# A change to a kernel

A Trainium2 kernel in raw Bass. Each change is traced through the code before it is run; then its result is given, and at the end why.

## The inputs

From the reference program:

~~~python
D_MODEL = 1024
BATCH = 1
SEQ = 512
DEPTH = 2
N_MIXERS = 3
POOL_WINDOWS = (2, 4, 8, 16)
POOL_GROUPS = len(POOL_WINDOWS)
POOL_GROUP_DIM = D_MODEL // POOL_GROUPS
SGU_CHUNK = 128
SGU_WIDTH = D_MODEL
SGU_HEAD_DIM = 128
SGU_HEADS = SGU_WIDTH // SGU_HEAD_DIM
MLA_HEADS = 16
MLA_Q_LORA = 256
MLA_KV_LORA = 128
MLA_NOPE = 128
MLA_ROPE = 64
MLA_V = 128
ROPE_THETA = 10000.0
Q_BLOCK = 128
D_FF = 4 * D_MODEL
RMS_EPS = 1e-6
LN_EPS = 1e-5
MAX_POS_OFFSET = 4096
N_POOL_LAYERS = len(range(0, DEPTH, N_MIXERS))
N_SGU_LAYERS = len(range(1, DEPTH, N_MIXERS))
N_MLA_LAYERS = len(range(2, DEPTH, N_MIXERS))
DEPTH_2 = 1
HEAD_DIM = 64
D_ATTN = D_MODEL // 2
D_RWKV = D_MODEL - D_ATTN
N_Q_HEADS = D_ATTN // HEAD_DIM
N_KV_HEADS = max(1, N_Q_HEADS // 4)
Q_PER_KV = N_Q_HEADS // N_KV_HEADS
D_KV = N_KV_HEADS * HEAD_DIM
WINDOW = 128
BLOCK = 128
N_BUCKETS = 32
MAX_DISTANCE = 128
N_RWKV_HEADS = D_RWKV // HEAD_DIM
LORA_DECAY = 64
LORA_ICLR = 64
LORA_GATE = 128
def setup_inputs(seed=0):
    out = dict(first_inputs(seed))
    for name, value in second_inputs(seed + 1).items():
        if name != "x":
            out[name + "_2"] = value
    return out
def setup_inputs(seed=0):
    import zlib
    import numpy as np
    out = dict(_drawn_inputs(seed))
    spreads = {}
    factors = {'sgu_ln_g': 2.818,
     'sgu_ln_b': 8.0,
     'norm_mix_post_2': 3.461,
     'norm_ffn_pre_2': 3.413,
     'norm_ffn_post_2': 4.987,
     'sinks_2': 8.0,
     'ln_x_g_2': 4.145,
     'ln_x_b_2': 4.465,
     'conv_b_2': 3.446}
    for name, (base, spread) in spreads.items():
        noise = np.random.default_rng([zlib.crc32(name.encode()), seed]).standard_normal(out[name].shape)
        drawn = base * np.exp(spread * noise) if base else spread * noise
        out[name] = __import__('jax').numpy.asarray(drawn.astype(out[name].dtype))
    for name, factor in factors.items():
        out[name] = (out[name] * factor).astype(out[name].dtype)
    return out
~~~

## The kernel

This version passes the check below. Parts that the changes do not touch are left out, as marked.

~~~python
import math
from contextlib import ExitStack
import numpy as np
import concourse.bass as bass
from concourse import mybir
F32 = mybir.dt.float32
FR = mybir.dt.float32r
ACT = mybir.ActivationFunctionType
ALU = mybir.AluOpType
AX = mybir.AxisListType.X
P = 128
D = 1024
# ... lines 13 to 137 left out
        self.sem, self.n = sem, 0
# ... lines 139 to 142 left out
class Places:
    def __init__(self, nc):
# ... lines 145 to 161 left out
        def stage(to, side=None):
# ... lines 163 to 258 left out
        s.close()
        brief.close()
        self.lu = self.bonus[:, :, :].rearrange("p i t -> p (i t)")[:, 0:1024].rearrange("p (g t) -> p g t", t=32)
        self.ub, self.y = (self.gT[:, 2 * q:2 * q + 2].rearrange("p i t -> p (i t)").rearrange("p (s t) -> p s t", t=32)
                           for q in range(2))
        ring = rings(1)
        m_parts, place = stage(self)
        self.m_hi = place("m_hi", [P, DT, T], FR)
        self.m_lo = place("m_lo", [P, DT, T], FR)
        s, place_s = stage(self)
        self.o_sq = place_s("o_sq", [P, 4, 8, 64])
        self.gs = place_s("gs", [P, 2, 4, 8])
        self.oT = place_s("oT", [P, 4, T])
        s.close()
        s, place_s = stage(self)
        self.mixed = place_s("mixed", [P, DT, T])
        s.close()
        m_parts.close()
        ring.close()
        late.close()
        mixer.close()
        ring = rings(2)
        s, place = stage(self)
        self.f_hi = place("f_hi", [P, DT, T], FR)
        self.f_lo = place("f_lo", [P, DT, T], FR)
        self.u3_hi = place("u3_hi", [P, 16, T], FR)
        self.u3_lo = place("u3_lo", [P, 16, T], FR)
        self.f = place("f", [P, DT, T])
        self.conv = place("conv", [P, 4, T])
        s.close()
        s, place = stage(self)
        self.sq_f = place("sq_f", [P, DT, T])
        self.rows_out = place("rows_out", [P, 4, D])
        s.close()
        self.ident = self.cst("ident")
        self.rstd_bank = self.bank[:, 5]
        self.rT = self.ar[:, :, 1]
        self.kk = self.ar[:, :, 0]
    def ring(self, s):
        hi, lo = self.rings[0 if s < SLABS["w_out"] else 1 if s < SLABS["ffn"] else 2]
        return hi[:, s % 2], lo[:, s % 2]
    def block(self, u):
        return u // 2, 2 * (u % 2), u % 2
    def cst(self, name, k=0, n=None):
        a = CONST_AT[name] + k
        return self.const[:, a:a + (n or dict(CONSTS)[name])]
    def col(self, name, k):
        return self.vec[:, VEC_AT[name] + k:VEC_AT[name] + k + 1]
    def modv(self, layer, part, k):
        a = 54 * layer + 8 * part + k
        return self.mod[:, a:a + 1]
    def ada_slot(self, g):
        n = g % ADA_RING
        return self.ada_ring[:, n] if n < ADA_RING - 1 else self.x_rows[:, :, :].rearrange("p j (a n) -> p (j a) n", a=2)
def added(norm, k):
    if norm in ADDED_ON_POOL:
        return "pool_added", 7 * ADDED_ON_POOL.index(norm) + k
    return "dve_added", 7 * ADDED_ON_DVE.index(norm) + k
def slab_sources(t):
    def block(w, k, cols):
        return w[512 * k:512 * k + 512, cols].rearrange("(k p) n -> p k n", p=P)
    def linear(w, kslabs, groups, k0=0):
        return [[(slice(0, 512), block(w, k0 + k, slice(512 * g, 512 * g + 512)))] for g in groups for k in range(kslabs)]
    def mlp(layer):
        w1, w2 = t["mlp_w1"][layer], t["mlp_w2"][layer]
        return [x for half in range(2)
                for x in linear(w1, 2, range(4 * half, 4 * half + 4)) + linear(w2, 4, range(2), 4 * half)]
    def ffn():
        up, down = t["w_ffn_up_2"], t["w_ffn_down_2"]
        out = []
        for half in range(2):
            for i in range(8):
                for k in range(2):
                    a = 2048 * half + 256 * i
                    out.append([(slice(256 * v, 256 * v + 256), block(up, k, slice(a + DFF * v, a + DFF * v + 256)))
                                for v in range(2)])
            out += linear(down, 4, range(2), 4 * half)
        return out
    out = mlp(0) + linear(t["sgu_w_in"], 2, range(4)) + linear(t["sgu_w_out"], 2, range(2)) + mlp(1)
    out += linear(t["w_in_2"], 2, range(5)) + linear(t["w_out_2"], 2, range(2)) + ffn()
# ... lines 339 to 348 stand in the diff
    sy.wait_ge(sem("bias_spread"), 16)
    sy.dma_start(m.bias[:, :, :], bass.AP(tensor=t["bias_rows"].tensor, offset=127,
                                          ap=[[383, P], [384 * P, 8], [1, 256]])).then_inc(sem("bias_in"), 16)
def inverses_in(sy, t, m, sem):
    sy.wait_ge(sem("inverted"), MILESTONE["inverted"])
    sy.dma_start(t["inverses"].rearrange("b s t -> b (s t)"), m.y.rearrange("p s t -> p (s t)")).then_inc(sem("inverses_out"), 16)
    sy.wait_ge(sem("inverses_out"), 16)
    sy.wait_ge(sem("xt_cleared"), 1)
    for j in range(4):
        if j >= 2:
            sy.wait_ge(sem("nu_full"), 2 * j - 2)
        for q in range(4):
            a = 32 * q + 8 * j
            sy.dma_start(m.xt[32 * q:32 * q + 32, j % 2, :, 32 * q:32 * q + 32],
                         t["inverses"][a:a + 8].rearrange("g s t -> s g t")).then_inc(sem(f"xt_in{j % 2}"), 16)
def sync_program(sy, t, out, m, sem):
    sy.dma_start(m.const[:, 0:P], t["const"][:, 0:P]).then_inc(sem("ident_in"), 16)
    sy.dma_start(m.vec_rows[:, :, :], t["vecs"].rearrange("(j p) n -> p j n", p=P)).then_inc(sem("vec_in"), 16)
    for g in range(12):
        if g >= ADA_RING:
            if g - ADA_RING in ADA_ON_DVE:
                sy.wait_ge(sem("ada_step"), 8 * (ADA_ON_DVE.index(g - ADA_RING) + 1))
            else:
                sy.wait_ge(sem("ada_rowed"), ADA_ON_PE.index(g - ADA_RING) + 1)
        elif g == ADA_RING - 1:
            sy.wait_ge(sem("x_turned"), 8)
        sy.dma_start(m.ada_slot(g), t["ada_w"][0, :, 512 * g:512 * g + 512]
                     .rearrange("(k p) n -> p k n", p=P)).then_inc(sem(f"ada_in{g % ADA_RING}"), 16)
    for s, parts in enumerate(slab_sources(t)):
        if s == SLABS["w_out"]:
            blocks_in(sy, t, m, sem)
        if s >= 2:
            sy.wait_ge(sem("hi_made"), s - 1)
            sy.wait_ge(sem("lo_made"), s - 1)
        if len(parts) == 1:
            (cols, src), = parts
            for k in (0, 2):
                sy.dma_start(m.raw[:, s % 2, k:k + 2, cols], src[:, k:k + 2]).then_inc(sem(f"raw_in{s % 2}"), 16)
        else:
            for cols, src in parts:
                sy.dma_start(m.raw[:, s % 2, :, cols], src).then_inc(sem(f"raw_in{s % 2}"), 16)
        if s == SLABS["w_out"]:
            bias_in(sy, t, m, sem)
        elif s == SLABS["w_out"] + 1:
            inverses_in(sy, t, m, sem)
    for half in range(2):
        cols = slice(512 * half, 512 * half + 512)
        sy.wait_ge(sem("rows_turned_out"), 4 * half + 4)
        sy.dma_start(out[0].rearrange("(j p) n -> p j n", p=P)[:, :, cols], m.rows_out[:, :, cols]).then_inc(sem("stored"), 16)
    sy.wait_ge(sem("stored"), 32)
def tensor_program(te, t, m, sem):
    bank, ident, ones = m.bank, m.ident, m.ones
    def emptied(group, n):
        engine, count = EMPTIED[group][n]
        te.wait_ge(sem(f"{engine}_emptied"), count)
    def slab(s, group, hi, lo, first, last, before_k=None, before_n=None, weights_stationary=True, k_outer=False, after_n=None):
        w_hi, w_lo = m.ring(s)
        te.wait_ge(sem("hi_made"), s + 1)
        te.wait_ge(sem("lo_made"), s + 1)
        order = [(n, k) for k in range(4) for n in range(4)] if k_outer else [(n, k) for n in range(4) for k in range(4)]
        for n, k in order:
            tile = slice(P * n, P * n + P)
            if first and k == 0:
                before_n(n)
            if n == 0 and before_k:
                before_k(k)
            if weights_stationary:
                three = ((w_hi[:, k, tile], hi[:, k]), (w_hi[:, k, tile], lo[:, k]),
                         (w_lo[:, k, tile], hi[:, k]))
            else:
                three = ((hi[:, k, tile], w_hi[:, k]), (hi[:, k, tile], w_lo[:, k]),
                         (lo[:, k, tile], w_hi[:, k]))
            for j, (a, b) in enumerate(three):
                mm = te.matmul(bank[:, n], a, b, start=first and k == 0 and j == 0, stop=last and k == 3 and j == 2)
            if last and k == 3 and n < 3:
                mm.then_inc(sem("tile_full"), 1)
            if after_n and k == 3 and n < 3:
                after_n(n)
        mm.then_inc(sem("slab_used"), 1)
    def norm_mean(norm, total):
# ... lines 429 to 599 left out
    heads = [(hp, i, slice(64 * hp, 64 * hp + 64)) for i in range(4) for hp in range(2)]
# ... lines 601 to 627 left out
    def blocks(part):
        if part == 0:
            te.wait_ge(sem("a_decayed"), MILESTONE["a_decayed"])
        else:
            te.wait_ge(sem("blocks_copied"), 4)
        for j in (2 * part, 2 * part + 1):
            tok = slice(P * j, P * j + P)
# ... lines 635 to 639 left out
    beside = {(1, 0, 3): decays, (1, 1, 3): rates, (2, 0, 1): key_norms, (2, 0, 3): key_norms_back,
              (2, 1, 3): lambda: blocks(0), (3, 0, 1): lambda: blocks(1)}
# ... lines 642 to 660 left out
    def head4(u):
        j, i0, slot = m.block(u)
        return [(2 * hp + ii, hp, ii, i0 + ii, slice(64 * hp, 64 * hp + 64)) for ii in range(2) for hp in range(2)]
    halves = [slice(0, 64), slice(64, 128)]
# ... lines 665 to 697 left out
    def pair(name, u, stationary):
        j, i0, slot = m.block(u)
        tok = slice(P * j, P * j + P)
# ... lines 701 to 705 left out
    def rows(u):
        j, i0, slot = m.block(u)
        tok = slice(P * j, P * j + P)
# ... lines 709 to 795 left out
        before = 2 * u if c else 2 * (u - 2) + 1
# ... lines 797 to 811 left out
    def gate(part):
        b = wide("gate", part)
        for i in range(2):
            mm = te.matmul(bank[:, b + i], m.tmp[:, 1, P * (2 * part + i):P * (2 * part + i) + P], m.zT[:, 1], start=True, stop=True)
        mm.then_inc(sem("wide_full"), 1)
    def bonuses(part):
        b = wide("bonus", part)
        te.wait_ge(sem("bonus_made"), 1)
        for i in range(2):
            mm = te.matmul(bank[:, b + i], m.cst("head_ones"), m.bonus[:, 2 * part + i], start=True, stop=True)
# ... lines 822 to 921 left out
def scalar_program(se, t, m, sem):
# ... lines 923 to 1078 left out
    def blocks(part):
        se.wait_ge(sem("blocks_full"), part + 1)
        se.wait_ge(sem("k_scaled"), MILESTONE["k_scaled"])
        for q in range(4):
            rr = slice(32 * q, 32 * q + 32)
            se.activation(m.lu[rr, 16 * part:16 * part + 16].rearrange("p (b i) t -> p b i t", i=4),
                          bank[rr, 4:8].rearrange("p b (i t) -> p b i t", i=4)[:, :, :, 32 * q:32 * q + 32],
                          ACT.Copy).then_inc(sem("blocks_copied"), 1)
# ... lines 1087 to 1112 left out
    blocks(0)
    split_to(first + 7)
    blocks(1)
# ... lines 1116 to 1156 left out
        to = m.o_rows[:, j, 2 * i0:2 * i0 + 4].rearrange("p (i h) d -> p h i d", h=2)
# ... lines 1158 to 1173 left out
    for u in range(UNITS):
# ... lines 1175 to 1188 left out
        else:
            for part in range(2):
                b = wide_full("gate", part)
                se.activation(m.gT[:, 2 * part:2 * part + 2], bank[:, b:b + 2], ACT.Copy).then_inc(sem("wide_emptied_act"), 1)
# ... lines 1193 to 1267 left out
def vector_program(ve, t, m, sem):
# ... lines 1269 to 1293 left out
        before = 8 * norm + k + 1
# ... lines 1295 to 1345 left out
        return ve.scalar_tensor_tensor(out=m.gain[:, at:at + 8], in0=m.mod[:, scale_at:scale_at + 8], scalar=1.0,
                                       in1=m.vec[:, norm_at:norm_at + 8], op0=ALU.add, op1=ALU.mult)
# ... lines 1348 to 1364 left out
        ve.scalar_tensor_tensor(out=m.tmp[:, k % 2], in0=m.xT[:, k], scalar=m.gain[:, k:k + 1], in1=m.rstd_bank,
                                op0=ALU.mult, op1=ALU.mult).then_inc(sem("h_scaled"), 1)
# ... lines 1367 to 1374 left out
        ve.scalar_tensor_tensor(out=m.pooled[:, 2 * g:2 * g + 2], in0=source[:, :, 16:], scalar=1.0 / POOL_WINDOWS[g], in1=hg,
                                op0=ALU.mult, op1=ALU.subtract)
# ... lines 1377 to 1481 left out
    for hh in range(DT):
        part = slice(P * hh, P * hh + P)
        n = own.on(ve.scalar_tensor_tensor(out=m.bs[:, part], in0=bank[:, 6 + hh // 4, P * (hh % 4):P * (hh % 4) + P],
                                           scalar=m.col("sgu_ln_b", hh), in1=m.bs[:, part], op0=ALU.mult, op1=ALU.add))
# ... lines 1486 to 1501 left out
        ve.scalar_tensor_tensor(out=m.tmp[:, hh % 2].rearrange("p (n t) -> p n t", n=4),
                                in0=bank[:, 4 + hh % 2].rearrange("p (n t) -> p n t", n=4), scalar=m.col("sgu_ln_g", hh),
                                in1=m.bs[:, P * hh:P * hh + P].unsqueeze(1).broadcast_to([P, 4, P]),
                                op0=ALU.mult, op1=ALU.add).then_inc(sem("heads_mixed"), 1)
# ... lines 1506 to 1514 left out
            if g and k == 0:
                for o in range(1, 4):
                    add_square(NORM_MLP1, o, m.sq_c)
        for n in range(4):
            o = 4 * g + n
            full(s + 1, group, n)
            ve.scalar_tensor_tensor(out=m.xT[:, o], in0=bank[:, n], scalar=m.modv(1, 2, o), in1=m.xT[:, o],
                                    op0=ALU.mult, op1=ALU.add).then_inc(sem("dve_emptied"), 1)
    for o in range(4, 8):
        add_square(NORM_MLP1, o, m.sq_c)
    mlp(1, NORM_MLP1, NORM_FINAL, lambda k: m.gain[:, 24 + k:25 + k], lambda k: m.modv(1, 3, k), m.u2_hi, m.u2_lo, m.sq_d)
    inverse_and_diagonal(NORM_FINAL)
    ve.wait_ge(sem("spread"), NORM_FINAL + 1)
    for k in range(DT):
        ve.scalar_tensor_tensor(out=m.xT[:, k], in0=m.xT[:, k], scalar=m.col("final_g", k), in1=m.rstd_bank,
                                op0=ALU.mult, op1=ALU.mult).then_inc(sem("x_final"), 1)
        if k >= 2:
            add_square(NORM_PROJ, k - 1, m.sq_d)
    add_square(NORM_PROJ, 7, m.sq_d)
    inverse_and_diagonal(NORM_PROJ)
    normalise_lo(NORM_PROJ, m.xT, m.h_lo, m.h_hi, lambda k: m.col("norm_mix_pre_2", k))
    dest = proj_dest(m)
    at = VEC_AT["rwkv_shift_mix_2"]
    ve.tensor_scalar(m.one_less[:, 0:14], m.vec[:, at:at + 14], -1.0, 1.0, ALU.mult, ALU.add).then_inc(sem("mix_complement"), 1)
    at = VEC_AT["k_a_2"]
    ve.tensor_scalar(m.one_less[:, 14:18], m.vec[:, at:at + 4], -1.0, 1.0, ALU.mult, ALU.add).then_inc(sem("mix_complement"), 1)
    ve.wait_ge(sem("mix_complement"), 2)
    shifted = {"n": 0}
    def shift(place, tiles):
        for n in tiles:
            o = PROJ_TILES[place][n]
            if o >= 6:
                shifted["n"] += 1
                ve.wait_ge(sem("shift_started"), shifted["n"])
                ve.scalar_tensor_tensor(out=dest[o][:, 1:], in0=bank[:, n, 0:T - 1], scalar=m.col("rwkv_shift_mix_2", o - 6),
                                        in1=dest[o][:, 1:], op0=ALU.mult, op1=ALU.add).then_inc(sem("dve_emptied"), 1)
    def decays():
        ve.wait_ge(sem("decay_copied"), MILESTONE["decay_copied"])
        n = own.on(ve.tensor_scalar(m.cum[:, :, :], m.cum[:, :, :], -EXP_M_HALF, None, ALU.mult))
        ve.wait_ge(own.sem, n)
        for i in range(4):
            ve.tensor_tensor_scan(m.cum[:, i], m.cst("chunk_start"), m.cum[:, i], 0.0, ALU.mult, ALU.add).then_inc(sem("cum_made"), 1)
    spread_inv = m.bT[:, :, :].rearrange("p j (i d) -> p j i d", i=4)
    rows2 = m.inv_rows[:, :, :, :].rearrange("p j i h -> p (j i h)")
    def keys_scaled():
        emptied(GROUPS["proj"] + 1, 1)
        for i in range(4):
            ins = ve.tensor_scalar(m.kk[:, i], m.kkT[:, i], m.col("k_k_2", i), None, ALU.mult)
        ins.then_inc(sem("keys_scaled"), 1)
    def key_norms():
        ve.wait_ge(sem("key_norms_rooted"), MILESTONE["key_norms_rooted"])
        n = own.on(ve.tensor_scalar(rows2, rows2, 1e-12, None, ALU.max))
        ve.wait_ge(own.sem, n)
        n = own.on(ve.reciprocal(rows2, rows2))
        ve.wait_ge(own.sem, n)
        ve.tensor_copy(spread_inv.rearrange("p j i (h d) -> p (j i h) d", h=2),
                       rows2.unsqueeze(2).broadcast_to([P, 32, 64])).then_inc(sem("key_norms_spread"), 1)
        ve.wait_ge(sem("key_norms_turned"), MILESTONE["key_norms_turned"])
        ve.tensor_tensor(m.kk, m.kk, bank[:, 4:8], ALU.mult).then_inc(sem("kk_normed"), 1)
    def keys_decayed():
        kk4, cum4 = (a.rearrange("p i (c s) -> p i c s", s=64) for a in (m.kk, m.cum[:, :, :]))
        ve.wait_ge(sem("kk_normed"), MILESTONE["kk_normed"])
        ve.wait_ge(sem("rates_copied"), MILESTONE["rates_copied"])
        n = own.on(ve.tensor_tensor(m.bT[:, :, :], m.kk, m.gT[:, :, :], ALU.mult))
        ve.wait_ge(own.sem, n)
        ve.wait_ge(sem("exps_made"), 2)
        ve.tensor_tensor(m.bT[:, :, :], m.bT[:, :, :], m.en[:, :, :], ALU.mult)
        for i in range(4):
            ins = ve.tensor_tensor(kk4[:, i, :, 1:], kk4[:, i, :, 1:], cum4[:, i, :, 0:63], ALU.mult)
        ins.then_inc(sem("a_decayed"), 1)
    def keys():
        ve.wait_ge(sem("key_norms_rooted"), MILESTONE["key_norms_rooted"])
        for i in range(4):
            n = own.on(ve.tensor_scalar(m.bonus[:, i], m.gT[:, i], m.col("k_a_2", i), m.one_less[:, 14 + i:15 + i], ALU.mult, ALU.add))
        ve.wait_ge(own.sem, n)
        ve.tensor_tensor(m.kkT[:, :, :], m.kkT[:, :, :], m.bonus[:, :, :], ALU.mult).then_inc(sem("k_scaled"), 1)
    def r_decayed():
        for i in range(4):
            ve.wait_ge(sem("dve_emptied"), EMPTIED[GROUPS["proj"] + 3][i][1])
            ins = ve.tensor_tensor(m.rT[:, i], m.rT[:, i], m.cum[:, i], ALU.mult)
# ... lines 1595 to 1601 stand in the diff
            part = m.outer[:, 0:r * (32 - r)].rearrange("p (s t) -> p s t", s=r)
            if r < 31:
                ve.wait_ge(own.sem, solved["n"])
            n = own.on(ve.tensor_tensor(part, m.ub[:, 0:r, r:r + 1].broadcast_to(size), m.y[:, r:r + 1, r:32].broadcast_to(size), ALU.mult))
            ve.wait_ge(own.sem, n)
            ins = ve.tensor_tensor(m.y[:, 0:r, r:32], m.y[:, 0:r, r:32], part, ALU.subtract)
            if r > 1:
                solved["n"] = own.on(ins)
            else:
                ins.then_inc(sem("inverted"), 1)
    solved = {"n": 0}
    first = SLABS["proj"]
    split_to(first + 2)
    shift(0, range(4))
    split_to(first + 3)
    decays()
    split_to(first + 4)
    shift(1, range(4))
    keys_scaled()
    split_to(first + 5)
    key_norms()
    keys_decayed()
    split_to(first + 6)
    keys()
    split_to(first + 8)
    shift(3, (0, 1))
    inverses(31, 26)
    shift(3, (2, 3))
    split_to(first + 9)
    r_decayed()
    inverses(25, 15)
    shift(4, (0,))
    inverses(14, 12)
    shift(4, (1,))
    inverses(11, 9)
    shift(4, (2,))
    inverses(8, 6)
    shift(4, (3,))
    inverses(5, 1)
    def wide_full(name, u):
        x = WIDE_AT[name, u]
        ve.wait_ge(sem("wide_full"), x + 1)
        return 2 * (x % 2)
    def scores(it):
        n, half = divmod(it, 2)
        j0 = 128 if n == 0 else 0
        s, sm = m.scores[:, :, j0:], m.small[:, half]
        sinks = m.sink[:, 4 * half:4 * half + 4]
        b = wide_full("scores", it)
        if it:
            ve.wait_ge(sem("wide_full"), WIDE_AT["probs", it - 1] + 1)
        else:
            ve.wait_ge(sem("bias_in"), 16)
        ve.tensor_tensor(s, bank[:, b:b + 2].rearrange("p b (i j) -> p (b i) j", i=2)[:, :, j0:],
                         m.bias[:, 4 * half:4 * half + 4, j0:], ALU.add).then_inc(sem("wide_emptied_dve"), 1)
        ve.wait_ge(sem("wide_emptied_dve"), WIDE_EMPTIED[WIDE_AT["scores", it]][1])
        if it >= 2:
            ve.wait_ge(sem("attn_taken"), it - 1)
        n = own.on(ve.tensor_reduce(sm[:, 0], s, AX, ALU.max))
        ve.wait_ge(own.sem, n)
        n = own.on(ve.tensor_tensor(sm[:, 0], sm[:, 0], sinks, ALU.max))
        ve.wait_ge(own.sem, n)
        ve.tensor_tensor(sm[:, 2], sinks, sm[:, 0], ALU.subtract)
        ve.tensor_scalar(sm[:, 1], sm[:, 0], -1.0, None, ALU.mult).then_inc(sem("tops_made"), 1)
    def take(it):
        n, half = divmod(it, 2)
        sm = m.small[:, half]
        ve.wait_ge(sem("scores_exped"), it + 1)
        n1 = own.on(ve.tensor_tensor(sm[:, 3], sm[:, 3], sm[:, 4], ALU.add))
        ve.wait_ge(own.sem, n1)
        n1 = own.on(ve.reciprocal(sm[:, 3], sm[:, 3]))
        ve.wait_ge(own.sem, n1)
        ve.wait_ge(sem("attn_summed"), it + 1)
        if n and half == 0:
            ve.wait_ge(sem("wide_full"), WIDE_AT["attn", n - 1] + 1)
        ve.tensor_tensor(m.a_rows[:, :, half], bank[:, 7, 0:256].rearrange("p (i d) -> p i d", i=4),
                         sm[:, 3].unsqueeze(2).broadcast_to([P, 4, 64]), ALU.mult).then_inc(sem("attn_taken"), 1)
    def masked(name, u, to, mask):
        slot = m.block(u)[2]
        b = wide_full(name, u)
        if u >= 2:
            ve.wait_ge(sem("unit_used"), u - 1)
        ve.tensor_tensor(to[:, slot], bank[:, b:b + 2].rearrange("p b (i n) -> p (b i) n", i=2),
                         m.cst(mask).unsqueeze(1).broadcast_to([P, 4, 256]), ALU.mult).then_inc(sem("wide_emptied_dve"), 1)
    def unit_ends(u):
        j, i0, slot = m.block(u)
        tok = slice(P * j, P * j + P)
        ve.wait_ge(sem("unit_used"), u + 1)
        ve.wait_ge(sem("pdiag_made"), u + 1)
        if u:
            ve.wait_ge(sem("o_full"), 2 * u)
        ve.tensor_tensor(m.rp[:, :, :], m.rT[:, i0:i0 + 2, tok], bank[:, 4, 0:256].rearrange("p (i t) -> p i t", i=2), ALU.add)
        for c in range(2):
            b, at = ((4, 256), (5, 256))[c]
            ins = ve.tensor_tensor(m.pt[:, :, c], m.pdiag[:, :, c], bank[:, b, at:at + 128].rearrange("p (i k) -> p i k", i=2), ALU.add)
        ins.then_inc(sem("pt_made"), 1)
    s_at = ((6, 0), (5, 384))
    def state(u, c):
        i0 = m.block(u)[1]
        b, at = s_at[c]
        ve.wait_ge(sem("o_full"), 2 * u + c + 1)
        ve.tensor_copy(m.state[:, i0:i0 + 2], bank[:, b, at:at + 128].rearrange("p (i d) -> p i d", i=2)).then_inc(sem("state_made"), 1)
    ve.memset(m.state[:, :, :], 0.0).then_inc(sem("state_cleared"), 1)
    scores(0)
    masked("pair_b", 0, m.m_b, "b_masks")
    masked("pair_k", 0, m.m_k, "key_masks")
    for u in range(UNITS):
        last = u + 1 == UNITS
        if u:
            state(u - 1, 1)
        if not last:
            scores(u + 1)
            masked("pair_b", u + 1, m.m_b, "b_masks")
            masked("pair_k", u + 1, m.m_k, "key_masks")
        take(u)
        if last:
            for part in range(2):
                b = wide_full("bonus", part)
                ve.tensor_tensor(m.bonus[:, 2 * part:2 * part + 2], bank[:, b:b + 2], m.vvT[:, 2 * part:2 * part + 2],
                                 ALU.mult).then_inc(sem("wide_emptied_dve"), 1)
# ... lines 1722 to 1728 stand in the diff
            ins.then_inc(sem("bonus_made"), 1)
    state(UNITS - 1, 1)
    o32, q32 = (a[:, :, :, :].rearrange("p j h d -> p (j h) d") for a in (m.o_rows, m.o_sq))
    mu, var = (m.gs[:, q].rearrange("p j h -> p (j h)") for q in range(2))
    def spread32(a):
        return a.unsqueeze(2).broadcast_to([P, 32, 64])
    ve.wait_ge(sem("o_copied"), UNITS)
    n = own.on(ve.tensor_reduce(mu, o32, AX, ALU.add))
    ve.wait_ge(own.sem, n)
    n = own.on(ve.tensor_scalar(mu, mu, 1.0 / 64, None, ALU.mult))
    ve.wait_ge(own.sem, n)
    ve.tensor_tensor(o32, o32, spread32(mu), ALU.subtract).then_inc(sem("o_centred"), 1)
    ve.wait_ge(sem("o_squared"), MILESTONE["o_squared"])
    ve.tensor_reduce(var, q32, AX, ALU.add).then_inc(sem("o_varied"), 1)
    ve.wait_ge(sem("o_rooted"), MILESTONE["o_rooted"])
    n = own.on(ve.reciprocal(var, var))
    ve.wait_ge(own.sem, n)
    ve.tensor_tensor(o32, o32, spread32(var), ALU.mult).then_inc(sem("o_scaled"), 1)
    for i in range(4):
        ve.wait_ge(sem("o_turned"), i + 1)
        n = own.on(ve.tensor_scalar(m.oT[:, i], bank[:, 4 + i], m.col("ln_x_g_2", i), m.col("ln_x_b_2", i), ALU.mult, ALU.add))
    ve.wait_ge(own.sem, n)
    ve.wait_ge(sem("wide_emptied_act"), WIDE_EMPTIED[WIDE_AT["gate", 1]][1])
    n = own.on(ve.tensor_tensor(m.oT[:, :, :], m.oT[:, :, :], m.bonus[:, :, :], ALU.add))
    ve.wait_ge(own.sem, n)
    ve.tensor_tensor(m.oT[:, :, :], m.oT[:, :, :], m.gT[:, :, :], ALU.mult).then_inc(sem("o_gated"), 1)
    ve.wait_ge(sem("mix_hi"), 1)
    ve.tensor_tensor(m.m_lo[:, 0:4], m.attnT[:, :, :], m.m_hi[:, 0:4].bitcast(F32), ALU.subtract).then_inc(sem("mix_lo"), 1)
    ve.wait_ge(sem("o_gated"), MILESTONE["o_gated"])
    ve.wait_ge(sem("mix_hi"), 2)
    ve.tensor_tensor(m.m_lo[:, 4:8], m.oT[:, :, :], m.m_hi[:, 4:8].bitcast(F32), ALU.subtract).then_inc(sem("mix_lo"), 1)
    squares = m.ar[:, :, :, :].rearrange("p i a t -> p (i a) t")
    for g in range(2):
        s = SLABS["w_out"] + 2 * g
        for k in range(2):
            split_to(s + k + 1)
            if g and k == 0:
                for o in range(1, 4):
                    add_square(NORM_POST, o, squares)
    for o in range(4, 8):
        add_square(NORM_POST, o, squares)
    inverse_and_diagonal(NORM_POST)
    ve.wait_ge(sem("spread"), NORM_POST + 1)
    for k in range(DT):
        n = own.on(ve.scalar_tensor_tensor(out=m.mixed[:, k], in0=m.mixed[:, k], scalar=m.col("norm_mix_post_2", k), in1=m.rstd_bank,
                                           op0=ALU.mult, op1=ALU.mult))
        ve.wait_ge(own.sem, n)
        ve.tensor_tensor(m.xT[:, k], m.xT[:, k], m.mixed[:, k], ALU.add).then_inc(sem("x_mixed2"), 1)
        if k >= 2:
            add_square(NORM_FFN, k - 1, squares)
    add_square(NORM_FFN, 7, squares)
    inverse_and_diagonal(NORM_FFN)
    normalise_lo(NORM_FFN, m.xT, m.f_lo, m.f_hi, lambda k: m.col("norm_ffn_pre_2", k))
    for half in range(2):
        s0, g0 = SLABS["ffn"] + 24 * half, GROUPS["ffn"] + 10 * half
        split_to(s0 + 1)
        for i in range(8):
            s, group = s0 + 2 * i, g0 + i
            split_to(s + 2)
            for n in range(4):
                place = 2 * i + 16 * half + 32 * (n // 2) + n % 2
                ve.wait_ge(sem("conv_started"), 32 * half + 4 * i + n + 1)
                step = own.on(ve.scalar_tensor_tensor(out=m.conv[:, n, 1:], in0=bank[:, n, 0:T - 1], scalar=m.col("conv_w_2", 64 + place),
                                                      in1=m.conv[:, n, 1:], op0=ALU.mult, op1=ALU.add))
                ve.wait_ge(own.sem, step)
                ve.scalar_tensor_tensor(out=m.conv[:, n, 2:], in0=bank[:, n, 0:T - 2], scalar=m.col("conv_w_2", place),
                                        in1=m.conv[:, n, 2:], op0=ALU.mult, op1=ALU.add).then_inc(sem("dve_emptied"), 1)
            split_to(s + 3)
            for n in range(2):
                tile = 16 * half + 2 * i + n
                ve.wait_ge(sem("gate_made"), tile + 1)
                emptied(group, 2 + n)
                ve.tensor_tensor(m.conv[:, n], m.conv[:, n], m.conv[:, 2 + n], ALU.mult).then_inc(sem("f_made"), 1)
                ve.wait_ge(sem("f_made"), tile + 1)
                ve.wait_ge(sem("f_hi_made"), tile + 1)
                ve.tensor_tensor(m.u3_lo[:, 2 * i + n], m.conv[:, n], m.u3_hi[:, 2 * i + n].bitcast(F32), ALU.subtract).then_inc(sem("f_lo_made"), 1)
        for g in range(2):
            s, group = s0 + 16 + 4 * g, g0 + 8 + g
            for k in range(4):
                split_to(s + k + 1)
                if half and g and k == 0:
                    for o in range(1, 4):
                        add_square(NORM_LAST, o, m.conv)
            for n in range(4):
                o = 4 * g + n
                full(s + 3, group, n)
                if half == 0:
                    ve.tensor_copy(m.f[:, o], bank[:, n]).then_inc(sem("dve_emptied"), 1)
                else:
                    ve.tensor_tensor(m.f[:, o], m.f[:, o], bank[:, n], ALU.add).then_inc(sem("dve_emptied"), 1)
    for o in range(4, 8):
        add_square(NORM_LAST, o, m.conv)
    inverse_and_diagonal(NORM_LAST)
    ve.wait_ge(sem("spread"), NORM_LAST + 1)
    for k in range(DT):
        n = own.on(ve.scalar_tensor_tensor(out=m.f[:, k], in0=m.f[:, k], scalar=m.col("norm_ffn_post_2", k), in1=m.rstd_bank,
                                           op0=ALU.mult, op1=ALU.mult))
        ve.wait_ge(own.sem, n)
        ve.tensor_tensor(m.xT[:, k], m.xT[:, k], m.f[:, k], ALU.add).then_inc(sem("x_finished"), 1)
def gpsimd_program(ge, t, m, sem):
    ge.dma_start(m.rel[0:32, :], t["rel_bias_2"]).then_inc(sem("rel_in"), 16)
    ge.dma_start(m.pooled[0:33, 6, 0:384], t["buckets"]).then_inc(sem("rel_in"), 16)
    ge.dma_start(m.sink[:, :], t["sinks_2"].broadcast_to([P, 8])).then_inc(sem("rel_in"), 16)
    ge.dma_start(m.pool_w[:, :, :, :].rearrange("p g k n -> p (g k) n"),
                 t["pool_w"][0].rearrange("g (k p) n -> p (g k) n", p=P)).then_inc(sem("pool_w_in"), 16)
    def add_square(norm, k, squares):
        ge.wait_ge(sem("squared"), 8 * norm + k + 1)
        if k > 1:
            name, count = added(norm, k - 1)
            ge.wait_ge(sem(name), count)
        ge.tensor_tensor(squares[:, 3], squares[:, 3], squares[:, (k - 1) % 3], ALU.add).then_inc(sem("pool_added"), 1)
    for k in range(1, DT):
        add_square(NORM_MIX0, k, m.pooled[:, 0:4])
    ge.wait_ge(sem("table_made"), MILESTONE["table_made"])
    ge.dma_start(t["scratch"], m.pooled[0:8, 7, 0:384]).then_inc(sem("table_out"), 16)
    ge.wait_ge(sem("set_up"), MILESTONE["set_up"])
    count = 0
    for g in range(4):
        source = m.h[:, 2 * g:2 * g + 2]
        ge.wait_ge(sem("h_made"), 2 * g + 2)
        if g:
            ge.wait_ge(sem("pooled_made"), g)
        a, w = 0, 1
        while w < POOL_WINDOWS[g]:
            if w > 1:
                ge.wait_ge(sem("windowed"), count)
            ge.tensor_tensor(m.sums[:, a, :, 16:], source[:, :, 16:], source[:, :, 16 - w:16 + T - w], ALU.add).then_inc(sem("windowed"), 1)
            count += 1
            source = m.sums[:, a]
            a, w = 1 - a, 2 * w
    ge.wait_ge(sem("x_mixed"), 8)
    ge.wait_ge(sem("mod_made"), 11)
    def load(u):
        ge.dma_start(m.ada1_ring[:, u % 2], t["ada_w"][1, :, 256 * u:256 * u + 256]
                     .rearrange("(k p) n -> p k n", p=P)).then_inc(sem(f"ada1_in{u % 2}"), 16)
    load(0)
    load(1)
    for u in range(2, ADA1_LOADS):
        ge.wait_ge(sem("ada1_step"), 8 * (u - 1))
        load(u)
    ge.wait_ge(sem("table_out"), 16)
    ge.dma_start(t["bias_rows"].rearrange("h p i -> p h i"), t["scratch"].unsqueeze(0).broadcast_to([P, 8, 384])).then_inc(sem("bias_spread"), 16)
    ge.wait_ge(sem("spread"), NORM_MIX1 + 1)
    ge.dma_start(m.ws[:, :, :], t["sgu_w_s"][0].rearrange("h t s -> t h s")).then_inc(sem("ws_in"), 16)
    ge.dma_start(m.bs_row[:, :], t["sgu_b_s"]).then_inc(sem("ws_in"), 16)
    ge.wait_ge(sem("normed_lo"), 8 * NORMED[NORM_PROJ] + 8)
    ge.wait_ge(sem("normed_hi"), 8 * NORMED[NORM_PROJ] + 8)
    ge.dma_start(m.tmp[0:64, 0], t["w_decay_up_2"]).then_inc(sem("lora_in"), 16)
    ge.dma_start(m.tmp[64:128, 0], t["w_iclr_up_2"]).then_inc(sem("lora_in"), 16)
    ge.dma_start(m.tmp[:, 1], t["w_gate_up_2"]).then_inc(sem("lora_in"), 16)
    ge.wait_ge(sem("exps_made"), 2)
    ge.tensor_copy(m.pc[:, :, :], m.cum[:, :, :].rearrange("p i (c s) -> p i c s", s=64)[:, :, :, 63]).then_inc(sem("decayed"), 1)
    ge.wait_ge(sem("k_scaled"), MILESTONE["k_scaled"])
    ge.tensor_tensor(m.kkT[:, :, :], m.kkT[:, :, :], m.en[:, :, :], ALU.mult).then_inc(sem("decayed"), 1)
# ... lines 1883 to 1890 stand in the diff
        j, i0, slot = m.block(u)
        pc = m.pc[:, i0:i0 + 2, 2 * j:2 * j + 2]
        if u:
            ge.wait_ge(sem("wide_full"), WIDE_AT["rows", u - 1] + 1)
        else:
            ge.wait_ge(sem("decayed"), 2)
        for q, src in enumerate((m.kkT, m.bT)):
            ins = ge.tensor_tensor(m.kend[:, q].rearrange("p i (c s) -> p i c s", c=2),
                                   src[:, i0:i0 + 2, P * j:P * j + P].rearrange("p i (c s) -> p i c s", c=2),
                                   pc.unsqueeze(3).broadcast_to([P, 2, 2, 64]), ALU.mult)
        ins.then_inc(sem("kend_made"), 1)
        if u:
            ge.wait_ge(sem("pt_made"), u)
        ge.tensor_tensor(m.pdiag[:, :, :, :], m.cst("ident64").unsqueeze(1).unsqueeze(1).broadcast_to([P, 2, 2, 64]),
                         pc.unsqueeze(3).broadcast_to([P, 2, 2, 64]), ALU.mult).then_inc(sem("pdiag_made"), 1)
    ge.wait_ge(sem("slab_used"), SLABS["w_out"])
    unit_scaled(0)
    for u in range(1, UNITS):
        unit_scaled(u)
def program(nc, t, out):
    m, sem = Places(nc), Sems(nc)
    tensor_program(nc.tensor, t, m, sem)
    scalar_program(nc.scalar, t, m, sem)
    vector_program(nc.vector, t, m, sem)
    gpsimd_program(nc.gpsimd, t, m, sem)
    sync_program(nc.sync, t, out, m, sem)
WEIGHTS = ["ada_w", "pool_w", "sgu_w_in", "sgu_w_s", "sgu_b_s", "sgu_w_out", "mlp_w1", "mlp_w2",
           "w_decay_up_2", "w_iclr_up_2", "w_gate_up_2", "w_out_2", "w_ffn_up_2", "w_ffn_down_2", "w_in_2",
           "rel_bias_2", "sinks_2"]
ONE_LAYER = ["sgu_w_in", "sgu_w_out", "w_decay_up_2", "w_iclr_up_2", "w_gate_up_2", "w_out_2",
             "w_ffn_up_2", "w_ffn_down_2", "w_in_2"]
def laid_out(inputs):
    arrays = {n: np.asarray(inputs[n]) for n in WEIGHTS}
    arrays["x"] = np.asarray(inputs["x"])
    for n in ONE_LAYER:
        arrays[n] = arrays[n][0]
    heads = np.concatenate([np.arange(64) + 64 * h for i in range(4) for h in (i, i + 4)])
    w_in, w_out = arrays["w_in_2"].copy(), arrays["w_out_2"].copy()
    w_in[:, :512] = arrays["w_in_2"][:, heads]
    w_out[:512] = arrays["w_out_2"][heads]
    w_in = np.concatenate([w_in[:, P * o:P * o + P] for tiles in PROJ_TILES for o in tiles], axis=1)
    arrays["w_in_2"], arrays["w_out_2"] = w_in, w_out
    flat = np.concatenate([np.asarray(inputs[n]).ravel() for n, _ in VECS])
    arrays["vecs"] = np.concatenate([flat, np.zeros(512 * P - flat.size, flat.dtype)]).reshape(512, P)
    arrays["const"], arrays["buckets"] = constants()
    return {n: np.ascontiguousarray(a) for n, a in arrays.items()}
def declared(nc, arrays):
    t = {n: nc.dram_tensor(f"in_{n}", a.shape, mybir.dt.from_np(a.dtype), kind="ExternalInput").ap()
         for n, a in arrays.items()}
    t["scratch"] = nc.dram_tensor("bias_table", (8, 384), F32, kind="Internal").ap()
    t["bias_rows"] = nc.dram_tensor("bias_rows", (8, P, 384), F32, kind="Internal").ap()
    t["blocks"] = nc.dram_tensor("blocks", (4, 32, 32, 32), F32, kind="Internal").ap()
    t["inverses"] = nc.dram_tensor("inverses", (P, 32, 32), F32, kind="Internal").ap()
    return t, nc.dram_tensor("out", (1, T, D), F32, kind="ExternalOutput").ap()
def kernel(**inputs):
    import concourse.bacc as bacc
    from concourse.bass_utils import run_bass_kernel_spmd
    arrays = laid_out(inputs)
    nc = bacc.Bacc("TRN2", target_bir_lowering=False, num_devices=1)
    program(nc, *declared(nc, arrays))
    r = run_bass_kernel_spmd(nc, [{f"in_{n}": a for n, a in arrays.items()}], core_ids=[0])
    return r.results[0]["out"]
~~~

## The check

Each version is built for the chip and then run in the instruction-level simulator with its race detector on. The run must end, and the outputs must be finite and agree with the reference within bounds. A version can fail by a data race, a semaphore race, a deadlock, NaN or inf, wrong values, a read of memory that it has not written, or a refusal by the build. The simulator fills memory that was never written with NaN and refuses most reads of bytes that still belong to an earlier tile. The race detector takes semaphore waits and drains, with what follows from them, as order. Queue order serves between TensorE's matmuls and transposes, except in the row-tile case below; on another engine it does not order a compute instruction's write after an earlier compute instruction's read, whatever the distance. It also counts as data races, when nothing orders them, two engines on one PSUM bank and 32-partition quadrant, reads included; two matmuls from different row tiles of one tiling mode into one bank and quadrant; and two Pool instructions in which different Q7 cores both read or both write the same 16 partitions, the cores being counted from each operand's start partition. A wait on an engine's compute instruction covers its earlier compute instructions. Most reads of SBUF or PSUM bytes last written under another tensor's name are refused, padding included.

## Change 1, to the kernel above

~~~diff
--- before.py
+++ after.py
@@ -339,10 +339,13 @@
     assert len(out) == N_SLABS
     return out
 def blocks_in(sy, t, m, sem):
-    sy.wait_ge(sem("blocks_out"), 16)
     sy.wait_ge(sem("k_scaled"), MILESTONE["k_scaled"])
-    for q in range(4):
-        sy.dma_start(m.ub[32 * q:32 * q + 32], t["blocks"][q].rearrange("s g t -> g s t")).then_inc(sem("blocks_in"), 16)
+    for part in range(2):
+        sy.wait_ge(sem("blocks_out"), 16 * part + 16)
+        for q in range(4):
+            a = 16 * part
+            sy.dma_start(m.ub[32 * q + a:32 * q + a + 16],
+                         t["blocks"][q, :, a:a + 16].rearrange("s g t -> g s t")).then_inc(sem("blocks_in"), 16)
 def bias_in(sy, t, m, sem):
     sy.wait_ge(sem("decayed"), 2)
     sy.wait_ge(sem("r_decayed"), MILESTONE["r_decayed"])
@@ -1595,7 +1598,7 @@
         ins.then_inc(sem("r_decayed"), 1)
     def inverses(high, low):
         if high == 31:
-            ve.wait_ge(sem("blocks_in"), 64)
+            ve.wait_ge(sem("blocks_in"), 128)
             ve.wait_ge(sem("y_cleared"), 1)
         for r in range(high, low - 1, -1):
             size = [P, r, 32 - r]
@@ -1722,7 +1725,7 @@
         unit_ends(u)
         state(u, 0)
         if u + 2 == UNITS:
-            ve.wait_ge(sem("blocks_out"), 16)
+            ve.wait_ge(sem("blocks_out"), 32)
             for i in range(4):
                 ins = ve.scalar_tensor_tensor(out=m.bonus[:, i], in0=m.rT[:, i], scalar=m.col("r_k_2", i), in1=m.kkT[:, i],
                                               op0=ALU.mult, op1=ALU.mult)
@@ -1883,8 +1886,10 @@
     ge.memset(m.y, 0.0).then_inc(sem("y_zeroed"), 1)
     ge.wait_ge(sem("y_zeroed"), 1)
     ge.memset(m.y.rearrange("p s t -> p (s t)")[:, 0:1024:33], 1.0).then_inc(sem("y_cleared"), 1)
-    ge.wait_ge(sem("blocks_copied"), 8)
-    ge.dma_start(t["blocks"].rearrange("q s g t -> (q s) g t"), m.lu).then_inc(sem("blocks_out"), 16)
+    for part in range(2):
+        gg = slice(16 * part, 16 * part + 16)
+        ge.wait_ge(sem("blocks_copied"), 4 * part + 4)
+        ge.dma_start(t["blocks"].rearrange("q s g t -> (q s) g t")[:, gg], m.lu[:, gg]).then_inc(sem("blocks_out"), 16)
     ge.wait_ge(sem("decayed"), 2)
     ge.memset(m.xt[:, :, :, :], 0.0).then_inc(sem("xt_cleared"), 1)
     def unit_scaled(u):
~~~

### Trace

1. The diff in order.
   - `blocks_in` (sync): one wait at 16 and four DMAs become two parts. Each part waits on `blocks_out` at `16 * part + 16` and issues four 16-partition DMAs from DRAM `t["blocks"]` into `m.ub`, each adding 16 to `blocks_in`.
   - `inverses` (vector): the wait on `blocks_in` goes from 64 to 128.
   - The bonus block (vector, `u + 2 == UNITS`): the wait on `blocks_out` goes from 16 to 32.
   - `gpsimd_program`: one DMA `m.lu` to `t["blocks"]` after `blocks_copied` 8 becomes two, after 4 and 8, each adding 16 to `blocks_out`.

2. Shapes. `t["blocks"]` is (4, 32, 32, 32), as q, s, g, t. On Pool, `rearrange("q s g t -> (q s) g t")[:, gg]` is [128, 16, 32], and `m.lu[:, gg]` is [128, 16, 32], since `lu` is 1024 columns split into 32 by 32. On sync, q = 1 and part = 1 give `t["blocks"][1, :, 16:32]`, [32, 16, 32], turned to [16, 32, 32]; the destination `m.ub[48:64]` is 16 partitions of [32, 32]. For q = 3 and part = 1 the destination is partitions 112 to 127. The eight pieces cover 0 to 127 once. The last dim is 32 contiguous floats on both sides. Shapes and indices agree with the old whole transfer, which put g on partition `32 * q + g`.

3. Who writes `lu` before each DMA? Scalar `blocks(part)` writes `m.lu[rr, 16 * part:16 * part + 16]` in four activations, each with `.then_inc(sem("blocks_copied"), 1)`. Part 0 brings the count to 4, part 1 to 8. Both parts run on the scalar engine, in that order, so 4 means the four of part 0, and a wait on an engine's compute instruction covers its earlier compute instructions. The Pool DMA of part 0 reads columns 0:16 while scalar part 1 may write 16:32; those bytes are disjoint. Closed by `blocks_copied`, `4 * part + 4`.

4. Does the bonus overwrite stay behind the reads of `lu`? `lu` lies over `m.bonus`. Vector waits on `blocks_out` at 32, which is the full sum of both DMAs, so both have finished reading. Closed by the sum.

5. Are the `m.ub` writes behind the earlier users of `gT`? `ub` is a view of `gT[:, 0:2]`. The wait on `k_scaled` now stands first in `blocks_in`. In `keys`, the vector engine reads `m.gT[:, i]` and the `k_scaled` increment sits on a later vector instruction; the read in `keys_decayed` is earlier still. Both parts' DMAs come after that wait. Closed.

6. Does `inverses(31, 26)` see all of `ub`? Two parts of four DMAs add 8 × 16 = 128, and the wait is at 128, the total, so it can be met only when all eight are complete. No other printed line waits on `blocks_in`. Closed.

7. Can the new waits form a cycle? Sync reaches part 0 at slab `w_out`, waiting on a Pool DMA that depends on scalar `blocks(0)`; part 1 depends on `blocks(1)`. The tensor engine's `blocks(1)` waits only on `blocks_copied` 4, and runs beside projection slabs that were queued before `w_out`. Sync formerly waited for both parts at the same point, so nothing is held longer. The lines at 642 to 660 are left out, but the `beside` table shows both parts within the projection. No cycle shows.

8. Which increments can meet the wait on `blocks_out` at 16? The writers are Pool's two DMAs:
   `ge.wait_ge(sem("blocks_copied"), 4 * part + 4)`
   `ge.dma_start(...).then_inc(sem("blocks_out"), 16)`
   Part 0 is issued at `blocks_copied` 4, part 1 at `blocks_copied` 8. Is part 1 issued only after part 0 is complete? Pool has no wait on `blocks_out` between them. The second wait counts scalar activations. Those depend on the tensor engine's `blocks(1)`, which waits on `blocks_copied` 4, and on `blocks_full`; none of these printed waits depends on `blocks_out`. Sync alone consumes the 16, and what it does next, the part 0 DMAs, only raises `blocks_in`, which vector awaits at 128, after both parts. So no printed path leads from completion of part 0's DMA to the issue of part 1's.

9. Does being on one Pool queue order the two completions? The Trainium skill's DMA page says a Pool DMA has all 16 SDMA engines each post a +1, that the engines finish independently, and that two DMAs in flight sharing one semaphore can satisfy a wait for the first's count with early completions of the second. It gives this as an observed fault, and advises one semaphore per in-flight slot. Here: if engines 0 to 14 have posted for part 0 and engine 0 has posted for part 1, `blocks_out` reads 16 while engine 15's share of part 0 is still in flight. Sync's wait at 16 then passes.

10. Consequence of that. Sync would issue the part 0 reads of `t["blocks"][q, :, 0:16]` with some rows not yet landed. That is also an unordered DRAM write and read, with the same root. In time, part 0 may well finish before scalar's `split_to(first + 7)` and `blocks(1)` are over, so values could come out right; the fault is in order, not necessarily in numbers. The check, however, counts a wait that different increments can meet, whatever the timing.

11. Do other shared DMA semaphores in the printed code use a partial count in this way? `stored` is awaited at 32 after both DMAs; `blocks_in` at 128, the full total; `ada1_in{u % 2}` is split by slot. The intermediate wait at 16 with a second DMA unordered behind it is new in this diff. The old version had a single DMA on `blocks_out`.

12. Weighing. Shapes, bytes, totals and slot reuse close by steps 2 to 7. The wait `sy.wait_ge(sem("blocks_out"), 16 * part + 16)` at part 0 can be met by increments of either DMA, since nothing orders part 1's issue after part 0's end. The unordered DRAM read is the secondary symptom of it. The forecast is a semaphore race on `blocks_out`.

Verdict before the run: it fails with a semaphore race (chance of passing: 8 in 100).

### Result

The version failed with a semaphore race.

~~~text
SemaphoreRace: SP (I-14268) waits for semaphore $214 blocks_out >= 16, which can be met by Pool (I-13858) (incremented it to 16) and also by Pool (I-13860) (incremented it to 32): on hardware the wait may pass after either.
~~~

## Trying a fix

Step 8 already found this. Pool I-13858 and I-13860 are the two parts' DMAs on `blocks_out`, $214, and SP's wait at 16 is I-14268. Pool must issue part 1 only after part 0's 16 have arrived; one wait there does this without another semaphore.

~~~diff
--- before.py
+++ after.py
@@ -1890,4 +1890,6 @@
         gg = slice(16 * part, 16 * part + 16)
         ge.wait_ge(sem("blocks_copied"), 4 * part + 4)
+        if part:
+            ge.wait_ge(sem("blocks_out"), 16)
         ge.dma_start(t["blocks"].rearrange("q s g t -> (q s) g t")[:, gg], m.lu[:, gg]).then_inc(sem("blocks_out"), 16)
     ge.wait_ge(sem("decayed"), 2)
~~~

Pool's second DMA now follows the full 16 of the first, so every increment from 17 to 32 comes after those that SP's first wait counts. Part 0 needs nothing from part 1, so no cycle arises. Totals stay 32 and 128, and the two parts use disjoint bytes. The remaining risk is a hidden data race on `m.ub`, whose first part is now written before the second part's wait; `k_scaled` likely covers its users. Chance of passing: 88 in 100.

The patched version passed the check.

The run confirms that part 1's issue behind part 0's full 16 closes the race, and no hidden race on `m.ub` or deadlock showed in the simulator; the patched version was not run on a chip. The patch cures the fault and keeps both parts and the early `m.ub` writes. It gives up any overlap of the two Pool DMAs. Apart from Pool's own new wait, sync's first wait is the only printed one on `blocks_out` below its total of 32.

## Why change 1 failed

Where DMAs alone raise the semaphore, a wait for at least a count is safe from an increment that it did not count only when that increment is ordered after the wait, or after the increments that it counted. Before the change one DMA alone raised `blocks_out`, so its 16 had a single meaning.

A chip is exposed too. By the Trainium skill's DMA page, all 16 engines post +1 for a Pool DMA and finish independently, so sync could read stale DRAM rows. How often the timing allows it is not run.

The trace in hindsight. Steps 8 and 9 decided it, and both hold. Recounted: 8 × 16 = 128 for `blocks_in`, 2 × 16 = 32 for `blocks_out`, and 15 + 1 = 16 for the mixed count. Step 7 rested partly on left-out lines, for the order of the projection work. The patched version keeps the same waits, adds one on Pool and completes, which settles that doubt in the simulator. Step 10's unordered DRAM read has the same root; in the patched version sync's wait at 16 can be met only by part 0's increments.

To carry over. When one DMA is split into several that share a semaphore, check every wait below the full total: each later DMA's increments must be ordered after that wait, or after the increments that it counts. Where neither order holds, a semaphore of its own for each DMA removes the race.
